# A change to a kernel

A Trainium2 kernel in raw Bass. Each change is traced through the code before it is run; then its result is given, and at the end why.

## The inputs

From the reference program:

~~~python
D_MODEL = 2048
BATCH = 1
SEQ = 256
DEPTH = 1
HEAD_DIM = 128
ATTN_WIDTH = 3 * D_MODEL // 4
N_ATTN_HEADS = ATTN_WIDTH // HEAD_DIM
ATTN_GROUPS = ((128, 1), (512, 4), (2048, 16))
N_GROUPS = len(ATTN_GROUPS)
HEADS_PER_GROUP = N_ATTN_HEADS // N_GROUPS
ATTN_OUT_WIDTH = HEADS_PER_GROUP * HEAD_DIM
BAND = 128
ROPE_THETA = 10000.0
POOL_WIDTH = D_MODEL // 4
POOL_WINDOWS = (2, 4, 8, 16)
POOL_GROUP = POOL_WIDTH // len(POOL_WINDOWS)
IN_WIDTH = 3 * ATTN_WIDTH + POOL_WIDTH + 2 * D_MODEL
PEER_HEADS = 8
PEER_QUERY_DIM = 256
PEER_HALF = PEER_QUERY_DIM // 2
PEER_N_KEYS = 128
PEER_N_EXPERTS = PEER_N_KEYS * PEER_N_KEYS
PEER_TOPK = 16
PEER_CHUNK = 128
EPS = 1e-6
CTX_LEN = 256
GRID_W = 64
DA_HEADS = 8
DA_HALF = HEAD_DIM // 2
MLA_HEADS = 8
MLA_NOPE = 128
MLA_ROPE = 64
MLA_V = 128
Q_RANK = 384
KV_RANK = 256
ROPE_DIM = 64
ROPE_BASE = 10000.0
D_FF = 5632
CONV_W = 3
N_MOD = 6
Q_BLOCK = 128
DA_WIDTH = DA_HEADS * HEAD_DIM
MLA_WIDTH = MLA_HEADS * MLA_V
def setup_inputs(seed=0):
    out = dict(first_inputs(seed))
    for name, value in second_inputs(seed + 1).items():
        if name != "x":
            out[name + "_2"] = value
    return out
def setup_inputs(seed=0):
    import zlib
    import numpy as np
    out = dict(_drawn_inputs(seed))
    spreads = {}
    factors = {'ada_b': 3.513,
     'norm1_g': 8.0,
     'pool_scale': 3.372,
     'norm2_g': 6.858,
     'final_g': 2.877,
     'norm1_w_2': 7.817,
     'q_norm_w_2': 8.0,
     'kv_norm_w_2': 8.0,
     'w_uq_2': 3.122,
     'lambda_q1_2': 4.538,
     'lambda_q2_2': 8.0,
     'lambda_k2_2': 8.0,
     'subln_w_2': 17.28,
     'norm2_w_2': 3.768,
     'conv_b_2': 8.0}
    for name, (base, spread) in spreads.items():
        noise = np.random.default_rng([zlib.crc32(name.encode()), seed]).standard_normal(out[name].shape)
        drawn = base * np.exp(spread * noise) if base else spread * noise
        out[name] = jnp.asarray(drawn.astype(out[name].dtype))
    for name, factor in factors.items():
        out[name] = (out[name] * factor).astype(out[name].dtype)
    return out
~~~

## The kernel

This version passes the check below. Parts that the changes do not touch are left out, as marked.

~~~python
from contextlib import ExitStack
import numpy as np
import concourse.bass as bass
from concourse import mybir
ALU = mybir.AluOpType
ACT = mybir.ActivationFunctionType
AX = mybir.AxisListType.X
F32 = mybir.dt.float32
F32R = mybir.dt.float32r
U32 = mybir.dt.uint32
BF16 = mybir.dt.bfloat16
P = 128
T = 256
D = 2048
KC = D // P
# ... lines 16 to 26 left out
EH = 8
TOPK = 16
# ... lines 29 to 34 left out
CTX = 256
TA = CTX + T
H2 = 8
SM_DA = 64 ** -0.5
SM_MLA = 192 ** -0.5
LAMBDA_INIT = 0.8 - 0.6
FF = 5632 // P
RING = 4
BANKS = 4
U = 8
PIECES = 4
APART = 64 / 1024
DEEP = 2 * PIECES
# ... lines 48 to 50 left out
ROW_SLOT = [r % 2 for r in range(14)] + [j % 4 for j in range(26)] + [(3, 0, 1)[j % 3] for j in range(12)] + \
# ... lines 52 to 59 left out
PB = 4
# ... lines 61 to 68 left out
OUTS = {}
# ... lines 70 to 73 left out
    OUTS[_name] = _t
    _t += _n
MIX_AFTER = 35
SPLIT, USED = {}, {}
# ... lines 78 to 83 left out
    SPLIT[_name], USED[_name] = _t, _n
# ... lines 85 to 103 left out
NORM_AT = {n[0]: i for i, n in enumerate(NORMS)}
ADDED = KC - 2
# ... lines 106 to 113 stand in the diff
        return sum(max(1, n[1] // 4) for n in ahead)
    if what == "scaled":
        return sum(n[1] for n in ahead)
    return sum(n[1] for n in ahead if n[4])
class Chain:
    def __init__(self, eng, sem):
        self.eng, self.sem, self.n, self.turn = eng, sem, 0, None
# ... lines 121 to 123 left out
    def sync(self):
        if self.turn is None:
            self.eng.wait_ge(self.sem, self.n)
        else:
            base, i, per = self.turn
            self.eng.wait_ge(self.sem, i * per + (base + self.n))
# ... lines 130 to 135 left out
    def leave(self, turns):
        base, _, per = self.turn
        assert self.n == per, (self.n, per)
        self.n, self.turn = base + per * turns, None
def build_program(nc, A, out):
    with ExitStack() as ctx:
        def sb(name, shape, dt=F32):
            return ctx.enter_context(nc.sbuf_tensor(name, shape, dt))
        def sem(name):
            return ctx.enter_context(nc.semaphore(name))
        hT = sb("hT", [P, KC, T])
# ... lines 147 to 149 left out
        mod1 = sb("mod1", [P, 96])
        mod2 = sb("mod2", [P, 96])
        modc = sb("modc", [P, 32])
        modt = sb("modt", [P, 16])
        coef = sb("coef", [P, KC])
        coef_f = sb("coef_f", [P, 2 * KC])[:, 0:KC]
        rs = sb("rs", [P, TA])
# ... lines 157 to 163 left out
        ring_low = nc.alloc_sbuf_tensor_at("ring_low", [P, RING, D], F32R, offset=nc.lookup_mloc("ring").addr)[:]
        def split_room(name, kb, *shape):
            return nc.alloc_sbuf_tensor_at(name, [P, *shape], F32R, offset=arena_at + int(kb * 1024))[:]
        ps = ctx.enter_context(nc.psum_tensor("ps", [P, 8, 512], F32))
        gates_dram = nc.dram_tensor("gates_scratch", (NG, P, NBLK, 16 * BLK), F32, kind="Internal").ap()
        def room(kb, *shape, dt=F32):
            n = int(np.prod(shape))
            at = int(kb * 256)
# ... lines 172 to 182 left out
        def vc(name):
            return vec[:, VEC[name][0]:VEC[name][1]]
        ada0 = [room(16 + 8 * j, D) for j in range(4)]
        X = room(0, KC, T)
        qk = room(16, 24, T)
        v1 = room(40, 2, HEADS * P)
        ga = room(52, KC, T)
# ... lines 190 to 200 left out
        sq1 = room(52, KC, T)
        XL1, XH1 = split_room("x_low_1", 52, KC, T), split_room("x_high_1", 68, KC, T)
        W1 = split_room("w_parts_1", 84 + APART, DEEP, PB * P)
        GH, GL = split_room("merged_high", 0, KC, T), split_room("merged_low", 16, KC, T)
        WO = split_room("w_parts_out", 32 + APART, DEEP, PB * P)
# ... lines 206 to 209 left out
        halves = cb[:, 1, :].bitcast(BF16).rearrange("p (a h j k) -> p a h j k", a=2, h=EH, j=TOPK)
# ... lines 211 to 218 left out
        XF = ada[:, :, :].rearrange("p a (b c) -> p (a b) c", c=T)
# ... lines 220 to 235 left out
        XL, XH = split_room("x_low", 0, KC, T), split_room("x_high", 16, KC, T)
        ATH, ATL = split_room("at_high", 32, 16, T), split_room("at_low", 48, 16, T)
        G = room(64, NBLK, 16 * BLK)
        WP = split_room("w_parts", 80 + APART, DEEP, PB * P)
        junk = ps[:, 4:8, :].rearrange("p a b -> p (a b)")
        gl = room(99.5, 2, T)
        sq_h, sq_g = room(0, KC, T), room(64, KC, T)
        ctxT = room(16, KC, T)
        sq_ctx = room(32, KC, T)
        X2 = nc.alloc_sbuf_tensor_at("x2", [P, KC, TA], F32, offset=arena_at + 81 * 1024)[:]
        X2L, X2H = split_room("x2_low", 81, KC, TA), split_room("x2_high", 49, KC, TA)
        W2 = split_room("w_parts_2", 113 + APART, DEEP, PB * P)
        q2 = room(0, H2, T)
# ... lines 249 to 296 left out
        acc_full = sem("acc_full")
# ... lines 298 to 334 left out
        merged = sem("merged")
# ... lines 336 to 338 left out
        root_ready = sem("root_ready")
        root_first = sem("root_first")
# ... lines 341 to 346 stand in the diff
        topf_ready = sem("topf_ready")
        ids_spread = sem("ids_spread")
# ... lines 349 to 377 left out
        lo_ready = sem("lo_ready")
        piece_used = sem("piece_used")
        xh_ready = sem("xh_ready")
        xl_ready = sem("xl_ready")
# ... lines 382 to 384 left out
        def _(sp):
# ... lines 386 to 421 left out
            first = OUTS["peer"] + 1 - RING
# ... lines 423 to 426 left out
            first = OUTS["q2"] + 1 - RING
# ... lines 428 to 440 left out
            first = OUTS["up"] + 1 - RING
# ... lines 442 to 456 left out
        def _(pool_e):
# ... lines 458 to 497 left out
            pool_e.wait_ge(acc_full, OUTS["peer"] + 32 * (TURNS - 1) + 16)
            pool_e.dma_start(ctxT, A["ctx"]).then_inc(ctx_in, 16)
        @block.scalar
        def _(act):
            ch = Chain(act, act_done)
            def act_fn(*a, **k):
                return nc.scalar.activation(*a, **k)
            def norm(name, src, sqd, dst, shift=None, cols=T, high_to=None, also_high=None):
# ... lines 506 to 510 left out
                act_fn(rs[:, 0:cols], rs[:, 0:cols], ACT.Sqrt).then_inc(std_ready, 1)
                if shift is not None:
                    for k in range(n):
                        act.wait_ge(scaled, before(name, "scaled") + k + 1)
                        act_fn(dst[:, k, :] if high_to is None else high_to[:, k, :], dst[:, k, :], ACT.Identity,
                               bias=shift[:, k:k + 1]).then_inc(shifted, 1)
                if also_high is not None:
                    act.wait_ge(shifted, before(name, "shifted") + n)
                    for b in range(4):
                        act_fn(also_high[:, 4 * b:4 * b + 4, :], dst[:, 4 * b:4 * b + 4, :], ACT.Copy)\
                            .then_inc(xh_ready, 1)
            def square(dst, src, **k):
                act_fn(dst, src, ACT.Square, **k).then_inc(sq_ready, 1)
            def root(name, **k):
                act.wait_ge(mean_ready, RUN[name] + 1)
# ... lines 526 to 540 stand in the diff
                    used, full = at_free(stage_name, i, per, u, j)
                    if fresh:
                        pass
                    elif full is None:
                        act.wait_ge(piece_used, used)
                    else:
                        act.wait_ge(acc_full, full)
                    m = (pieces * u + j) % DEEP
                    act_fn(parts[:, m, 0:w], ring[:, slot, j * PB * P:j * PB * P + w], ACT.Copy)\
                        .then_inc(hi_ready, 1)
            def tile_in(name, i, per, u):
                act.wait_ge(w_slot[u % RING], i * (16 * per // RING) + 16 * ((TILES[name] + u) // RING + 1))
# ... lines 553 to 555 left out
            for b in range(4):
                act_fn(X[:, 4 * b:4 * b + 4, :], hT[:, 4 * b:4 * b + 4, :], ACT.Square).then_inc(squared, 1)
            act.wait_ge(var_ready, 1)
            act_fn(rs[:, 0:T], rs[:, 0:T], ACT.Sqrt).then_inc(std_ready, 1)
            act.wait_ge(gain_ready, 1)
            def x_chunk(k):
                act.wait_ge(a0_used, 2 * k + 2)
                ch.tick(act_fn(coef[:, k:k + 1], mod1[:, 16 + k:17 + k], ACT.Identity, scale=vc("norm1_g")[:, k:k + 1],
                               bias=coef_f[:, k:k + 1]))
# ... lines 565 to 567 left out
                act_fn(XH1[:, k, :], X[:, k, :], ACT.Copy).then_inc(x1_high, 1)
# ... lines 569 to 602 left out
            for k in range(36):
                o = OUTS["gate"] + k + (4 if k > MIX_AFTER else 0)
                act.wait_ge(acc_full, o + 1)
                if k < 4:
                    act_fn(pads[0][:, k, PAD:], ps[:, o % BANKS, 0:T], ACT.Copy).then_inc(acc_free, 1)
                else:
# ... lines 609 to 612 left out
                    to = ga[:, k - 4, :] if k < 20 else gb[:, k - 20, :]
                    act_fn(to, ps[:, o % BANKS, 0:T], ACT.Sigmoid).then_inc(acc_free, 1)
                if k == MIX_AFTER:
                    for g in range(4):
                        o = OUTS["gate"] + MIX_AFTER + 1 + g
                        act.wait_ge(acc_full, o + 1)
                        act_fn(pool[:, g, :], ps[:, o % BANKS, 0:T], ACT.Copy,
                               scale=vc("pool_scale")[:, g:g + 1]).then_inc(acc_free, 1)
                u = (k - 1) // 4
                if k % 4 == 1 and u < 8:
                    act.wait_ge(max_ready, u + 1)
                    s = sc1[:, :, 0:P * (u % 2 + 1)]
                    act_fn(s, s, ACT.Exp, bias=small[:, 0:1], accum_out=small[:, 1:2]).then_inc(exp_ready, 1)
                if k % 4 == 2 and u < 8:
# ... lines 627 to 630 left out
                    act_fn(pt1[:, 0:w], ps[:, 6:8, :].rearrange("p a b -> p (a b)")[:, 0:w], ACT.Copy)\
                        .then_inc(pt_copied, 1)
                if k % 4 == 0 and k:
                    u = k // 4 - 1
# ... lines 635 to 647 stand in the diff
                elif n < 18:
                    tile_in("wq", 0, 0, n - 16)
                    high(WP, "wq", 0, 0, n - 16, n - 16, fresh=True)
                else:
                    root_table()
                if n >= 3:
                    c = n - 3
# ... lines 655 to 661 stand in the diff
                       ps[:, 4 + h % 2, :].rearrange("p (t c k) -> p t c k", t=2, c=2), ACT.Copy)\
                    .then_inc(score_copied, 1)
            for n in range(16):
                if n + 2 < 16:
                    tile_in("wq", 0, 0, n + 2)
                    high(WP, "wq", 0, 0, n + 2, (n + 2) % RING)
                o = OUTS["wq"] + n
                act.wait_ge(acc_full, o + 1)
                act_fn(pq[:, n, :], ps[:, o % BANKS, 0:T], ACT.Copy).then_inc(acc_free, 1)
# ... lines 671 to 673 left out
            def hold(n):
                o = OUTS["ahead"] + n
                act.wait_ge(acc_full, o + 1)
                act_fn(held[:, n, :], ps[:, o % BANKS, 0:T], ACT.Gelu).then_inc(acc_free, 1)
            def spread(tb):
                act.wait_ge(topf_ready, tb + 1)
                for j in range(2):
                    act_fn(ids_wide[j], topf.rearrange("p (h s) k -> p h s k", s=2)[:, :, j, :].unsqueeze(3)
                           .broadcast_to([P, EH, TOPK, TOPK]), ACT.Copy).then_inc(ids_spread, 1)
# ... lines 683 to 724 left out
                            tile_in("first", 0, 0, u)
# ... lines 726 to 740 left out
                    tile_in("first", 0, 0, u + 1)
# ... lines 742 to 749 left out
            def gelu(i, u):
                act.wait_ge(acc_full, i * 32 + (OUTS["peer"] + u + 1))
# ... lines 752 to 772 left out
            peer_turn(TURNS - 1, last=True)
            root_table()
# ... lines 775 to 781 stand in the diff
            def out_copy(o, to, n=T):
                act.wait_ge(acc_full, o + 1)
                src = ps[:, o % BANKS, 0:n]
                if len(to.shape) == 3:
                    src = src.rearrange("p (a b) -> p a b", a=to.shape[1])
                return act_fn(to, src, ACT.Copy)
            def root_of(name, cols):
                act.wait_ge(var_ready, NORM_AT[name] + 1)
                act_fn(rs[:, 0:cols], rs[:, 0:cols], ACT.Sqrt).then_inc(std_ready, 1)
            for n in range(31):
# ... lines 792 to 812 left out
                elif name == "c2":
                    to = ckv[:, u, :] if u < 2 else kr if u == 2 else cq[:, u - 3, :]
# ... lines 815 to 826 left out
            for n in range(16):
                to = kn[:, n, :] if n < 8 else vm[:, :, (n - 8) * P:(n - 7) * P]
# ... lines 829 to 831 left out
            def stage_exp(u):
                two = u < 16
                act.wait_ge(max_ready, 8 + 1 + u + 1)
                for j in range(2 if two else 1):
                    c = 4 * (u % 3) + j
                    ins = act_fn(prob[u % 3][:, j, :], ps[:, 2 * (u % 3) + j, :], ACT.Exp,
                                 bias=small[:, c:c + 1], scale=SM_DA if two else SM_MLA,
# ... lines 839 to 855 left out
            for s in range(32 + 1):
# ... lines 857 to 862 left out
                if s in (17, 18):
                    four = slice(4 * (s - 17), 4 * (s - 17) + 4)
                    act.wait_ge(o_copied, 8 + 16)
                    act_fn(sq8[:, four, :], mix[:, four, :], ACT.Square).then_inc(sub_sq, 1)
# ... lines 867 to 869 left out
                if s in (28, 29):
                    four = slice(4 * (s - 28), 4 * (s - 28) + 4)
                    act.wait_ge(mixed, s - 27)
                    act_fn(MH[:, four, :], mix[:, four, :], ACT.Copy).then_inc(mix_high, 1)
# ... lines 874 to 876 left out
            for n in range(1, KC + 3):
# ... lines 878 to 885 left out
                if n >= 3:
                    c = n - 3
# ... lines 888 to 894 stand in the diff
                act_fn(gp[p % 2][:, 1:T + 1], ps[:, (OUTS["up"] + 2 * p) % BANKS, 0:T], ACT.Copy)\
                    .then_inc(g_row, 1)
# ... lines 897 to 933 left out
        def _(pe):
            mm = nc.tensor.matmul
# ... lines 936 to 944 left out
            def blocks(to, slot, n, moving, at=0):
# ... lines 946 to 959 left out
            def piece(to, parts, m, wait, slot, at, first, n, high, low, k_all):
                pe.wait_ge(lo_ready, wait)
                for b in range(n):
                    k = first + b
                    w_high = parts[:, m, b * P:(b + 1) * P]
                    w_low = ring_low[:, slot, (at + b) * P:(at + b + 1) * P]
                    mm(to, w_high, high(k), start=(k == 0), stop=False)
                    mm(to, w_high, low(k), start=False, stop=False)
                    ins = mm(to, w_low, high(k), start=False, stop=(k == k_all - 1))
                return ins
            def split_tile(name, i, per, u, to, parts, high, low, slot=None):
                for j in range(PIECES):
                    ins = piece(to, parts, (PIECES * u + j) % DEEP,
# ... lines 973 to 993 stand in the diff
                if last:
                    ins.then_inc(sum_ready, 1)
# ... lines 996 to 1003 stand in the diff
                    if u >= 2 and run not in SUMS_ADDED:
                        sum_squares(run, u - 2, u - 1, sq1)
                if run in SUMS_ADDED:
                    sum_added(run, sq1)
                for c in range(ADDED, KC):
                    sum_squares(run, c, c + 1, sq1, last=(c == KC - 1))
            def split_values(name, i, per, m, bank_of, parts, high, low, tbs, turn=0):
                for t in range(2):
                    u = 2 * m + t
                    for j in range(PIECES):
                        pe.wait_ge(lo_ready, i * (per * PIECES) + (16 + SPLIT[name] + PIECES * u + j + 1))
                        for tb in range(tbs):
                            to, tok = bank_of(tb), slice(tb * P, (tb + 1) * P)
                            for b in range(2):
                                k = 8 * t + 2 * j + b
                                cols = slice(b * 2 * P, (b + 1) * 2 * P)
                                w_high = parts[:, (PIECES * u + j) % DEEP, cols]
# ... lines 1021 to 1026 left out
                        ins.then_inc(piece_used if j < PIECES - 1 else acc_full, 1)
# ... lines 1028 to 1030 left out
            for k in range(KC):
                pe.wait_ge(x1_ready, k + 1)
                for j in range(PIECES):
                    pe.wait_ge(lo_ready, 16 + SPLIT["qk"] + PIECES * k + j + 1)
                    for t in range(PB):
                        u = PB * j + t
                        to, cols = ps[:, u // 2, (u % 2) * T:(u % 2 + 1) * T], slice(t * P, (t + 1) * P)
                        w_high = W1[:, (PIECES * k + j) % DEEP, cols]
# ... lines 1039 to 1091 left out
            for k in range(36):
                o = OUTS["gate"] + k + (4 if k > MIX_AFTER else 0)
                one(TILES["gate"] + k, o,
                    lambda s, b: blocks(ps[:, b, 0:T], s, KC, lambda c: X[:, c, :]).then_inc(acc_full, 1))
                if k == MIX_AFTER:
                    pe.wait_ge(pooled, 1)
                    for g in range(4):
                        o = OUTS["gate"] + MIX_AFTER + 1 + g
                        bank(o)
                        mm(ps[:, o % BANKS, 0:T], mixw[:, g, :], pads[2][:, g, PAD:], start=True, stop=True)\
                            .then_inc(acc_full, 1)
# ... lines 1103 to 1112 left out
            for t in range(8):
                src = attn if t % 2 == 0 else pool
                pe.wait_ge(w_slot[t % RING], 16 * ((TILES["branch"] + t) // RING + 1))
                for n in range(4):
# ... lines 1117 to 1125 stand in the diff
                    pe.wait_ge(score_copied, h - 1)
                for tb in range(2):
                    for j in range(2):
                        c = 2 * h + j
                        ins = mm(ps[:, 4 + h % 2, (2 * tb + j) * P:(2 * tb + j + 1) * P],
                                 pq[:, c, tb * P:(tb + 1) * P], keys[:, c, :], start=True, stop=True)
# ... lines 1132 to 1138 stand in the diff
                split_tile("wq", 0, 0, n, ps[:, o % BANKS, 0:T], WP, lambda k: XH[:, k, :], lambda k: XL[:, k, :])
                if n % 2 == 0 and n:
# ... lines 1141 to 1149 left out
            def ahead(u, ks=range(KC)):
                tile, o = TILES["ahead"] + u, OUTS["ahead"] + u
# ... lines 1152 to 1157 left out
                if ks[-1] == KC - 1:
                    ins.then_inc(acc_full, 1)
# ... lines 1160 to 1176 left out
            for u in range(16):
                bank(OUTS["first"] + u)
                for j in range(PIECES):
                    if u == 0:
                        pe.wait_ge(at_ready, PB * (j + 1) + TWO)
# ... lines 1182 to 1184 left out
                    ins.then_inc(piece_used if j < PIECES - 1 else acc_full, 1)
            def expert_tile(i, u):
                pe.wait_ge(acc_free, i * 32 + (OUTS["peer"] + u + 1))
                xh, xl = (XH, XL) if u < 16 else (ATH, ATL)
                for j in range(PIECES):
                    if u == 16:
                        pe.wait_ge(at_ready, i * 16 + (16 + PB * (j + 1) + TWO))
# ... lines 1192 to 1194 left out
                    ins.then_inc(piece_used if j < PIECES - 1 else acc_full, 1)
# ... lines 1196 to 1203 left out
            sum_added("a2", sq_h)
            sum_added("a2", sq_g, 5)
# ... lines 1206 to 1212 stand in the diff
                bank(OUTS["q2"] + u)
                split_tile("q2", 0, 0, u, ps[:, u % BANKS, 0:T], W2, x_high, x_low)
            pe.wait_ge(xl_ready, X_LOW["ctx"] + 4)
# ... lines 1216 to 1228 left out
            def turn_rope(n):
# ... lines 1230 to 1232 left out
                mm(ps[:, 4 + n % 2, 0:w], cst("perm2"), src, start=True, stop=True).then_inc(rotated, 1)
            for m in range(4):
                bank(OUTS["v2"] + 2 * m + 1)
                split_values("v2", 0, 0, m,
                             lambda tb: ps[:, (OUTS["v2"] + 2 * m + tb // 2) % BANKS, (tb % 2) * T:(tb % 2 + 1) * T],
                             W2, X2H, X2L, 4, turn=22)
# ... lines 1239 to 1304 left out
            for s in range(32 + 1):
# ... lines 1306 to 1311 left out
                if s in (19, 21):
# ... lines 1313 to 1316 left out
                    for j in range(2):
                        ins = mm(ps[:, 1 + 2 * j, :], ones, sq8[:, 4 * b + 2 * j:4 * b + 2 * j + 2, :],
                                 start=True, stop=True)
                    ins.then_inc(sub_sum, 1)
# ... lines 1321 to 1327 stand in the diff
                    for j in range(PIECES):
                        ins = piece(ps[:, (OUTS["up"] + u) % BANKS, 0:T], WF, (PIECES * u + j) % DEEP,
                                    i * (U * PIECES) + (16 + SPLIT["up"] + PIECES * u + j + 1),
                                    u % RING, PB * j, PB * j, PB, lambda k: XH[:, k, :], lambda k: XL[:, k, :], KC)
                        ins.then_inc(piece_used if j < PIECES - 1 else acc_full, 1)
# ... lines 1333 to 1336 left out
            def down_tiles(i, last=False):
                for n in range(4):
                    pe.wait_ge(acc_free, i * 4 + (OUTS["down"] + n + 1))
                    for p in range(12):
# ... lines 1341 to 1345 left out
                        ins.then_inc(piece_used if p < 11 else acc_full, 1)
# ... lines 1347 to 1354 left out
        def _(dve):
            ch = Chain(dve, dve_done)
            vv = nc.vector
            def ada_static(tile, to):
                r = tile - 32
                at = row_room[ROW_SLOT[r]]
# ... lines 1361 to 1374 left out
            def gain_of(scale, g):
                ch.link(vv.scalar_tensor_tensor(coef[:], scale, 1.0, g, ALU.add, ALU.mult))
            def mean(name):
                dve.wait_ge(sum_ready, RUN[name] + 1)
                vv.tensor_scalar(rs[:, 0:T], ps[:, 4, 0:T], 1.0 / D, EPS, ALU.mult, ALU.add).then_inc(mean_ready, 1)
            def invert(name):
                dve.wait_ge(root_ready, RUN[name] + 1)
                ch.link(vv.reciprocal(rs[:, 0:T], rs[:, 0:T]))
            def add_squares(name, c, ready, *squares):
                dve.wait_ge(sq_ready, SQUARES[name] + ready)
                for sqd in squares:
                    ins = vv.tensor_tensor(sqd[:, 0, :], sqd[:, 0, :], sqd[:, c, :], ALU.add)
                    if c == ADDED - 1:
                        ins.then_inc(squares_added, 1)
                    else:
# ... lines 1390 to 1413 stand in the diff
            dve.sem_inc(a_free, TWO)
            dve.sem_inc(at_ready, TWO)
            dve.sem_inc(g_copied, OHB)
            dve.sem_inc(g_full, OHB)
            def low(parts, ready, u, slot, n=PIECES * PB, pieces=PIECES):
                for j in range(pieces):
                    w = min(PB, n - PB * j) * P
                    m = (pieces * u + j) % DEEP
                    cols = slice(j * PB * P, j * PB * P + w)
# ... lines 1423 to 1434 stand in the diff
                    r = 2 * k + j
                    dve.wait_ge(a0_slot[r % 4], 16 * (r // 4 + 1))
                    vv.tensor_tensor_reduce(ada0[r % 4], ada0[r % 4], cb[:, 0, :], 1.0, 0.0, ALU.mult, ALU.add,
                                            mod1[:, 16 * j + k:16 * j + k + 1]).then_inc(a0_used, 1)
# ... lines 1439 to 1445 left out
            vv.tensor_scalar(rs[:, 0:T], ps[:, 4, 0:T], 1.0 / D, EPS, ALU.mult, ALU.add).then_inc(var_ready, 1)
            dve.wait_ge(std_ready, 1)
            ch.link(vv.reciprocal(rs[:, 0:T], rs[:, 0:T]))
            def scale_x(b):
                vv.tensor_tensor(X[:, 4 * b:4 * b + 4, :], hT[:, 4 * b:4 * b + 4, :],
                                 rs[:, 0:T].unsqueeze(1).broadcast_to([P, 4, T]), ALU.mult).then_inc(scaled_x, 1)
# ... lines 1452 to 1477 left out
            at = 40
# ... lines 1479 to 1493 left out
            def pool_rows():
# ... lines 1495 to 1497 left out
                for level in range(4):
                    to = pads[1 + level % 2]
# ... lines 1500 to 1511 left out
            for u in range(8):
# ... lines 1513 to 1531 left out
                for _ in range(GATE_ROWS[u] - 2):
                    ada_static(at, mod1[:, at:at + 1])
# ... lines 1534 to 1541 stand in the diff
                    vv.tensor_tensor(g[:, c, :], g[:, c, :], ps[:, o % BANKS, 0:T], ALU.mult).then_inc(acc_free, 1)
                if t % 2:
                    c = 4 * (t // 2)
# ... lines 1545 to 1552 stand in the diff
                dve.wait_ge(a_slot[slot], a_wait + 16 * (m // 2 + 1))
                if r < 8 and r % 2 == 0:
                    ch.link(vv.tensor_tensor_reduce(junk, ada[:, slot, :], cb[:, 1, :], 1.0, 0.0, ALU.mult,
                                                    ALU.add, modt[:, 12 + m:13 + m]))
                else:
                    vv.tensor_tensor_reduce(ada[:, slot, :], ada[:, slot, :], cb[:, 0, :], 1.0, 0.0,
                                            ALU.mult, ALU.add, modt[:, m:m + 1]).then_inc(a_free, 1)
            def keep_rows(a_wait, at4, at8):
                dve.wait_ge(a_free, a_wait)
                ch.tick(vv.tensor_copy(mod2[:, at4], modt[:, 0:4]))
# ... lines 1563 to 1571 stand in the diff
                                            ALU.mult, ALU.add).then_inc(acc_free, 1)
                    if n == 1:
                        dve.wait_ge(c_silu, 3)
                    row_of_next(n - 1, junk_wo, 16 * TWO_SLOTS)
# ... lines 1576 to 1582 stand in the diff
                    ins = vv.max(to_v[:, r, 0:8], rows[:, r, :])
                ch.link(ins)
# ... lines 1585 to 1606 left out
            for tb in range(2):
                half = slice(tb * KC, (tb + 1) * KC)
                vv.tensor_copy(topf, topi[:, half, :]).then_inc(topf_ready, 1)
# ... lines 1610 to 1660 left out
            def low_of_first(b):
                four = slice(4 * b, 4 * b + 4)
# ... lines 1663 to 1750 left out
            dve.wait_ge(sum_ready, RUN["a2"] + 1)
            ch.link(vv.tensor_scalar(rs[:, T:2 * T], ps[:, 4, 0:T], 1.0 / D, EPS, ALU.mult, ALU.add))
# ... lines 1753 to 1759 stand in the diff
                rope(n, 12 + n, 4 + n % 2, src, w, rope2[0][:, 0:m, :], rope2[1][:, 0:m, :],
                     both("cos2", m), both("sin2", m))
            def to_next(c):
                vv.scalar_tensor_tensor(hT[:, c, :], hT[:, c, :], vc("final_g")[:, c:c + 1], rs[:, T:2 * T],
# ... lines 1764 to 1827 left out
            def mix_low(b):
                four = slice(4 * b, 4 * b + 4)
# ... lines 1830 to 1838 left out
            for s in range(32):
# ... lines 1840 to 1849 left out
                if s in (24, 25):
                    four = slice(4 * (s - 24), 4 * (s - 24) + 4)
# ... lines 1852 to 1855 left out
                if s in (26, 27):
                    four = slice(4 * (s - 26), 4 * (s - 26) + 4)
# ... lines 1858 to 1867 left out
            for n in range(1, 17):
                low(WO2 if n < 15 else WF, SPLIT["wo2"] + PIECES * (n + 1) + 1, n + 1, (n + 1) % RING)
                c, o = n - 1, OUTS["wo2"] + n - 1
                dve.wait_ge(acc_full, o + 1)
                vv.scalar_tensor_tensor(hT[:, c, :], ps[:, o % BANKS, 0:T], mod2[:, 32 + c:33 + c], hT[:, c, :],
                                        ALU.mult, ALU.add).then_inc(acc_free, 1)
# ... lines 1874 to 1877 left out
            ch.sync()
            dve.sem_inc(conv_ready, TWO)
# ... lines 1880 to 1886 stand in the diff
                g, c = gp[p % 2], gc[p % 2]
                dve.wait_ge(g_row, i * 4 + (p + 1))
                ch.link(vv.tensor_scalar(c, g[:, 1:T + 1], cw[:, 1, f], vc("conv_b_2")[:, f], ALU.mult, ALU.add))
                ch.link(vv.scalar_tensor_tensor(c, g[:, 0:T], cw[:, 0, f], c, ALU.mult, ALU.add))
                vv.scalar_tensor_tensor(c, g[:, 2:T + 2], cw[:, 2, f], c, ALU.mult, ALU.add)\
                    .then_inc(conv_ready, 1)
            def hidden(i, p):
# ... lines 1894 to 1896 left out
                dve.wait_ge(acc_full, i * U + (o + 1))
# ... lines 1898 to 1953 left out
def constants():
# ... lines 1955 to 1979 left out
    low = p % 32 < 16
# ... lines 1981 to 2046 left out
~~~

## The check

Each version is built for the chip and then run in the instruction-level simulator with its race detector on. The run must end, and the outputs must be finite and agree with the reference within bounds. A version can fail by a data race, a semaphore race, a deadlock, NaN or inf, wrong values, a read of memory that it has not written, or a refusal by the build. The simulator fills memory that was never written with NaN and refuses most reads of bytes that still belong to an earlier tile.

## Change 1, to the kernel above

~~~diff
--- before.py
+++ after.py
@@ -106,8 +106,12 @@
 SUMS_ADDED = {"a2": 2, "b2": 3, "f2": 4}
 RUN = {"b1": 0, "a2": 1, "ctx": 2, "b2": 3, "f2": 4}
 SQUARES = {"b1": 0, "a2": KC, "ctx": 3 * KC, "b2": 3 * KC + 4, "f2": 4 * KC + 4}
-X_LOW = {"b1": 8, "a2": 12, "ctx": 16, "b2": 24}
-X_HIGH = {"b1": 8, "a2": 12, "ctx": 16, "b2": 20}
+X_LOW = {"b1": 8, "a2": 16, "ctx": 24, "b2": 32}
+X_HIGH = {"b1": 8, "a2": 16, "ctx": 24, "b2": 28}
+UNITS = {"b1": 0, "a2": 8, "ctx": 16, "b2": 20}
+X_BY_DVE = (3, 7, 11, 15)
+X_OF_ACT = {"b1": 0, "a2": 12, "ctx": 24, "b2": 40}
+X_OF_DVE = {"b1": 0, "a2": 4, "b2": 8}
 def before(name, what):
     ahead = NORMS[:NORM_AT[name]]
     if what == "squares":
@@ -341,6 +345,7 @@
         unit_ready = sem("unit_ready")
         squares_added = sem("squares_added")
         x_ready = sem("x_ready")
+        x_of_dve = sem("x_of_dve")
         final_ready = sem("final_ready")
         score_ready = sem("score_ready")
         score_copied = sem("score_copied")
@@ -526,15 +531,20 @@
                 act_fn(rs[:, 0:T], rs[:, 0:T], ACT.Sqrt, **k).then_inc(root_ready, 1)
             def root_table():
                 act_fn(small[:, 15:16], cst("ones")[:, 0:1], ACT.Sqrt)
-            def shift_high(name, z, x, xh, gain, shift, blocks=range(4)):
-                at = KC * RUN[name]
+            def shift_high(name, z, x, xh, gain, shift, blocks, n=4, skip=()):
                 for b in blocks:
-                    act.wait_ge(unit_ready, at // 4 + b + 1)
-                    for k in range(4 * b, 4 * b + 4):
-                        act_fn(x[:, k, :], z[:, k, :], ACT.Identity, bias=shift[:, k:k + 1],
-                               scale=gain[:, k:k + 1]).then_inc(x_ready, 1)
-                    act.wait_ge(x_ready, at + 4 * b + 4)
-                    act_fn(xh[:, 4 * b:4 * b + 4, :], x[:, 4 * b:4 * b + 4, :], ACT.Copy).then_inc(xh_ready, 1)
+                    act.wait_ge(unit_ready, UNITS[name] + b + 1)
+                    for k in range(n * b, n * b + n):
+                        if k not in skip:
+                            act_fn(x[:, k, :], z[:, k, :], ACT.Identity, bias=shift[:, k:k + 1],
+                                   scale=gain[:, k:k + 1]).then_inc(x_ready, 1)
+                    end = n * b + n
+                    act.wait_ge(x_ready, X_OF_ACT[name] + sum(k not in skip for k in range(end)))
+                    if end - 1 in skip:
+                        act.wait_ge(x_of_dve, X_OF_DVE[name] + sum(k in skip for k in range(end)))
+                    act_fn(xh[:, n * b:n * b + n, :], x[:, n * b:n * b + n, :], ACT.Copy).then_inc(xh_ready, 1)
+            def shift_high_pairs(name, z, x, xh, gain, shift):
+                shift_high(name, z, x, xh, gain, shift, range(KC // 2), 2, X_BY_DVE)
             def high(parts, stage_name, i, per, u, slot, n=PIECES * PB, pieces=PIECES, fresh=False):
                 for j in range(pieces):
                     w = min(PB, n - PB * j) * P
@@ -635,13 +645,20 @@
                     act.wait_ge(o_ready, u + 1)
                     act_fn(attn[:, u // 2, (u % 2) * P:(u % 2 + 1) * P], ps[:, 7, 256:384], ACT.Copy)\
                         .then_inc(o_copied, 1)
+            def merged_high(b):
+                act.wait_ge(merged, b + 1)
+                act_fn(GH[:, 4 * b:4 * b + 4, :], ga[:, 4 * b:4 * b + 4, :], ACT.Copy).then_inc(xh_ready, 1)
+            merged_high(0)
+            merged_high(1)
             act.wait_ge(c2_in, 32)
             act_fn(cb[:, 0, :], cb[:, 0, :], ACT.Silu).then_inc(c_silu, 1)
             act_fn(cb[:, 1, :], cb[:, 1, :], ACT.Silu).then_inc(c_silu, 1)
-            for b in range(4):
-                act.wait_ge(merged, b + 1)
-                act_fn(GH[:, 4 * b:4 * b + 4, :], ga[:, 4 * b:4 * b + 4, :], ACT.Copy).then_inc(xh_ready, 1)
-            for n in range(KC + 3):
+            merged_high(2)
+            for n in range(2):
+                tile_in("wo", 0, 0, n)
+                high(WO, "wo", 0, 0, n, n, fresh=True)
+            merged_high(3)
+            for n in range(2, KC + 3):
                 if n < 16:
                     tile_in("wo", 0, 0, n)
                     high(WO, "wo", 0, 0, n, n % RING)
@@ -655,7 +672,7 @@
                     act.wait_ge(acc_free, BANKS + OUTS["wo"] + c + 1)
                     square(sq1[:, c, :], hT[:, c, :])
             root("b1")
-            shift_high("b1", sq1, XF, XH, coef, mod1[:, 48:64])
+            shift_high_pairs("b1", sq1, XF, XH, coef, mod1[:, 48:64])
             def score_out(h):
                 act.wait_ge(score_ready, h + 1)
                 act_fn(score.rearrange("p (t c) k -> p t c k", t=2)[:, :, 2 * h:2 * h + 2, :],
@@ -775,7 +792,7 @@
             squares_of(KC - 1)
             root("a2", scale=1.0 / D)
             act_fn(rs[:, T:2 * T], rs[:, T:2 * T], ACT.Sqrt).then_inc(root_first, 1)
-            shift_high("a2", sq_h, X2[:, :, CTX:], X2H[:, :, CTX:], coef_f, mod2[:, 0:KC])
+            shift_high_pairs("a2", sq_h, X2[:, :, CTX:], X2H[:, :, CTX:], coef_f, mod2[:, 0:KC])
             act.wait_ge(ctx_in, 16)
             for b in range(4):
                 square(sq_ctx[:, 4 * b:4 * b + 4, :], ctxT[:, 4 * b:4 * b + 4, :])
@@ -888,7 +905,7 @@
                     act.wait_ge(acc_free, BANKS + OUTS["wo2"] + c + 1)
                     square(sq1[:, c, :], hT[:, c, :])
             root("b2")
-            shift_high("b2", sq1, X, XH, coef, mod2[:, 48:64])
+            shift_high_pairs("b2", sq1, X, XH, coef, mod2[:, 48:64])
             def gate_row(i, p):
                 act.wait_ge(acc_full, i * U + (OUTS["up"] + 2 * p + 1))
                 act.wait_ge(conv_ready, i * 4 + (p + TWO - 1))
@@ -973,21 +990,30 @@
                                 i * (per * PIECES) + (16 + SPLIT[name] + PIECES * u + j + 1),
                                 u % RING if slot is None else slot, PB * j, PB * j, PB, high, low, KC)
                     ins.then_inc(piece_used if j < PIECES - 1 else acc_full, 1)
-            def split_pair(name, i, per, parts, to, high, low, x_low):
+            def split_pair(name, i, per, parts, to, high, low, x_low, halves=1):
                 for j in range(PIECES):
-                    pe.wait_ge(xl_ready, x_low + j + 1)
                     for t in range(2):
                         if j == 0:
                             bank(OUTS[name] + t)
-                        ins = piece(to[t], parts, PIECES * t + j,
-                                    i * (per * PIECES) + (16 + SPLIT[name] + PIECES * t + j + 1),
-                                    t, PB * j, PB * j, PB, high, low, KC)
-                        if j == PIECES - 1:
-                            ins.then_inc(acc_full, 1)
-                        elif t == 0:
-                            ins.then_inc(piece_used, 1)
-                        elif j == PIECES - 2:
-                            ins.then_inc(piece_used, PIECES - 1)
+                        pe.wait_ge(lo_ready, i * (per * PIECES) + (16 + SPLIT[name] + PIECES * t + j + 1))
+                    n = PB // halves
+                    for half in range(halves):
+                        pe.wait_ge(xl_ready, x_low + halves * j + half + 1)
+                        for t in range(2):
+                            for b in range(n * half, n * half + n):
+                                k = PB * j + b
+                                w_high = parts[:, PIECES * t + j, b * P:(b + 1) * P]
+                                mm(to[t], w_high, high(k), start=(k == 0), stop=False)
+                                mm(to[t], w_high, low(k), start=False, stop=False)
+                                ins = mm(to[t], ring_low[:, t, k * P:(k + 1) * P], high(k), start=False,
+                                         stop=(k == KC - 1))
+                            if half == halves - 1:
+                                if j == PIECES - 1:
+                                    ins.then_inc(acc_full, 1)
+                                elif t == 0:
+                                    ins.then_inc(piece_used, 1)
+                                elif j == PIECES - 2:
+                                    ins.then_inc(piece_used, PIECES - 1)
             def sum_squares(name, c, ready, sqd, b=4, last=False):
                 pe.wait_ge(sq_ready, SQUARES[name] + ready)
                 ins = mm(ps[:, b, 0:T], ones, sqd[:, c, :], start=(c == 0), stop=(c == KC - 1))
@@ -996,8 +1022,8 @@
             def sum_added(name, sqd, b=4):
                 pe.wait_ge(squares_added, SUMS_ADDED[name])
                 mm(ps[:, b, 0:T], ones, sqd[:, 0, :], start=True, stop=False)
-            def split_summed(name, parts, high, low, run):
-                for u in range(16):
+            def split_summed(name, parts, high, low, run, first=0):
+                for u in range(first, 16):
                     bank(OUTS[name] + u)
                     split_tile(name, 0, 0, u, ps[:, (OUTS[name] + u) % BANKS, 0:T], parts,
                                lambda k: high[:, k, :], lambda k: low[:, k, :])
@@ -1117,9 +1143,9 @@
                     o = OUTS["branch"] + 4 * t + n
                     bank(o)
                     blocks(ps[:, o % BANKS, 0:T], t, 4, lambda c: src[:, c, :], at=4 * n).then_inc(acc_full, 1)
-            pe.wait_ge(merged, 4)
-            pe.wait_ge(xl_ready, 4 + 4)
-            split_summed("wo", WO, GH, GL, "b1")
+            split_pair("wo", 0, 0, WO, [ps[:, (OUTS["wo"] + t) % BANKS, 0:T] for t in range(2)],
+                       lambda k: GH[:, k, :], lambda k: GL[:, k, :], 4)
+            split_summed("wo", WO, GH, GL, "b1", 2)
             def keys_of(h):
                 pe.wait_ge(acc_free, BANKS + OUTS["wq"] + 2 * h + 2)
                 if h >= 2:
@@ -1132,7 +1158,7 @@
                 ins.then_inc(score_ready, 1)
             pe.wait_ge(keys_in, 16)
             split_pair("wq", 0, 0, WP, [ps[:, (OUTS["wq"] + t) % BANKS, 0:T] for t in range(2)],
-                       lambda k: XH[:, k, :], lambda k: XL[:, k, :], X_LOW["b1"])
+                       lambda k: XH[:, k, :], lambda k: XL[:, k, :], X_LOW["b1"], 2)
             for n in range(2, 16):
                 o = OUTS["wq"] + n
                 bank(o)
@@ -1206,7 +1232,7 @@
             for c in range(ADDED, KC):
                 sum_both(c)
             x_high, x_low = (lambda k: X2H[:, k, CTX:]), (lambda k: X2L[:, k, CTX:])
-            split_pair("q2", 0, 0, W2, [ps[:, t, 0:T] for t in range(2)], x_high, x_low, X_LOW["a2"])
+            split_pair("q2", 0, 0, W2, [ps[:, t, 0:T] for t in range(2)], x_high, x_low, X_LOW["a2"], 2)
             for c in range(KC):
                 sum_squares("ctx", c, c // 4 + 1, sq_ctx, last=(c == KC - 1))
             for u in range(2, 8):
@@ -1321,7 +1347,7 @@
             pe.wait_ge(xl_ready, X_LOW["ctx"] + 4 + 4)
             split_summed("wo2", WO2, MH, ML, "b2")
             split_pair("up", 0, 0, WF, [ps[:, (OUTS["up"] + t) % BANKS, 0:T] for t in range(2)],
-                       lambda k: XH[:, k, :], lambda k: XL[:, k, :], X_LOW["b2"])
+                       lambda k: XH[:, k, :], lambda k: XL[:, k, :], X_LOW["b2"], 2)
             def up_tiles(i, first):
                 for u in range(first, U):
                     pe.wait_ge(acc_free, i * U + (OUTS["up"] + 2 * (u // 2) + 2))
@@ -1390,24 +1416,26 @@
                         ch.tick(ins)
                 if c < ADDED - 1:
                     ch.sync()
-            def unit(src, z, b):
-                four = slice(4 * b, 4 * b + 4)
-                vv.tensor_tensor(z[:, four, :], src[:, four, :], rs[:, 0:T].unsqueeze(1).broadcast_to([P, 4, T]),
+            def unit(src, z, b, n=4):
+                some = slice(n * b, n * b + n)
+                vv.tensor_tensor(z[:, some, :], src[:, some, :], rs[:, 0:T].unsqueeze(1).broadcast_to([P, n, T]),
                                  ALU.mult).then_inc(unit_ready, 1)
-            def x_low(name, x, xh, xl, b):
-                four = slice(4 * b, 4 * b + 4)
+            def x_low(name, x, xh, xl, b, n=4):
+                some = slice(n * b, n * b + n)
                 dve.wait_ge(xh_ready, X_HIGH[name] + b + 1)
-                vv.tensor_tensor(xl[:, four, :], x[:, four, :], xh[:, four, :].bitcast(F32), ALU.subtract)\
+                vv.tensor_tensor(xl[:, some, :], x[:, some, :], xh[:, some, :].bitcast(F32), ALU.subtract)\
                     .then_inc(xl_ready, 1)
-            def split_unit(name, src, z, x, xh, xl):
-                unit(src, z, 0)
-                unit(src, z, 1)
-                x_low(name, x, xh, xl, 0)
-                unit(src, z, 2)
-                x_low(name, x, xh, xl, 1)
-                unit(src, z, 3)
-                x_low(name, x, xh, xl, 2)
-                x_low(name, x, xh, xl, 3)
+            def split_unit(name, src, z, x, xh, xl, gain, shift):
+                for m in range(KC // 2 + 2):
+                    if m < KC // 2:
+                        unit(src, z, m, 2)
+                        k = 2 * m + 1
+                        if k in X_BY_DVE:
+                            dve.wait_ge(unit_ready, UNITS[name] + m + 1)
+                            vv.tensor_scalar(x[:, k, :], z[:, k, :], gain[:, k:k + 1], shift[:, k:k + 1], ALU.mult,
+                                             ALU.add).then_inc(x_of_dve, 1)
+                    if m >= 2:
+                        x_low(name, x, xh, xl, m - 2, 2)
             dve.sem_inc(acc_free, BANKS)
             dve.sem_inc(lo_ready, 16)
             dve.sem_inc(piece_used, PIECES - 1)
@@ -1423,12 +1451,6 @@
                     dve.wait_ge(hi_ready, ready + j)
                     vv.tensor_tensor(ring_low[:, slot, cols], ring[:, slot, cols], parts[:, m, 0:w].bitcast(F32),
                                      ALU.subtract).then_inc(lo_ready, 1)
-            def lows(x, xh, xl, ahead):
-                for b in range(4):
-                    c = slice(4 * b, 4 * b + 4)
-                    dve.wait_ge(xh_ready, ahead + b + 1)
-                    vv.tensor_tensor(xl[:, c, :], x[:, c, :], xh[:, c, :].bitcast(F32), ALU.subtract)\
-                        .then_inc(xl_ready, 1)
             dve.wait_ge(c_silu, 1)
             def rows(k):
                 for j in range(2):
@@ -1534,8 +1556,15 @@
                     at += 1
             dve.wait_ge(a_free, 2 + 64)
             ch.link(vv.tensor_tensor(mod1[:, 32:96], mod1[:, 32:96], vc("ada_b")[:, 32:96], ALU.add))
+            gain_of(mod1[:, 64:80], vc("norm2_g"))
+            def merged_low(b):
+                c = slice(4 * b, 4 * b + 4)
+                dve.wait_ge(xh_ready, 4 + b + 1)
+                vv.tensor_tensor(GL[:, c, :], ga[:, c, :], GH[:, c, :].bitcast(F32), ALU.subtract).then_inc(xl_ready, 1)
             for t in range(8):
                 g = ga if t % 2 == 0 else gb
+                if t >= 6:
+                    low(WO, SPLIT["wo"] + PIECES * (t - 6) + 1, t - 6, t - 6)
                 for n in range(4):
                     o, c = OUTS["branch"] + 4 * t + n, 4 * (t // 2) + n
                     dve.wait_ge(acc_full, o + 1)
@@ -1545,8 +1574,9 @@
                     dve.wait_ge(acc_free, BANKS + OUTS["branch"] + 4 * (t + 1))
                     vv.tensor_tensor(ga[:, c:c + 4, :], ga[:, c:c + 4, :], gb[:, c:c + 4, :], ALU.add)\
                         .then_inc(merged, 1)
-            gain_of(mod1[:, 64:80], vc("norm2_g"))
-            lows(ga, GH, GL, 4)
+                if t >= 2 and t % 2 == 0:
+                    merged_low(t // 2 - 1)
+            merged_low(3)
             def row_of_next(r, junk, a_wait):
                 m = r // 2 if r < 8 else r - 4
                 slot = m % 2
@@ -1563,9 +1593,8 @@
                 ch.tick(vv.tensor_copy(mod2[:, at8], modt[:, 4:12]))
                 ch.link(vv.tensor_copy(modc[:, at4], modt[:, 12:16]))
             for n in range(17):
-                for t in ((0, 1) if n == 0 else (n + 1,)):
-                    low(WO if t < 16 else WP, SPLIT["wo"] + PIECES * t + 1, t, t % RING)
                 if n:
+                    low(WO if n < 15 else WP, SPLIT["wo"] + PIECES * (n + 1) + 1, n + 1, (n + 1) % RING)
                     c, o = n - 1, OUTS["wo"] + n - 1
                     dve.wait_ge(acc_full, o + 1)
                     vv.scalar_tensor_tensor(hT[:, c, :], ps[:, o % BANKS, 0:T], mod1[:, 32 + c:33 + c], hT[:, c, :],
@@ -1576,7 +1605,7 @@
             dve.wait_ge(acc_free, BANKS + OUTS["wq"])
             mean("b1")
             invert("b1")
-            split_unit("b1", hT, sq1, XF, XH, XL)
+            split_unit("b1", hT, sq1, XF, XH, XL, coef, mod1[:, 48:64])
             keep_rows(TWO + 64 + 12, slice(0, 4), slice(32, 40))
             def best(to_v, to_i, rows, n):
                 for r in range(n):
@@ -1753,7 +1782,7 @@
             vv.scalar_tensor_tensor(rs[:, 0:T], rs[:, T:2 * T], EPS * D, ps[:, 5, 0:T], ALU.mult, ALU.add)\
                 .then_inc(mean_ready, 1)
             invert("a2")
-            split_unit("a2", hT, sq_h, X2[:, :, CTX:], X2H[:, :, CTX:], X2L[:, :, CTX:])
+            split_unit("a2", hT, sq_h, X2[:, :, CTX:], X2H[:, :, CTX:], X2L[:, :, CTX:], coef_f, mod2[:, 0:KC])
             def turn_rope(n):
                 src, w = rope_step(n)
                 m = w // T
@@ -1880,7 +1909,7 @@
             dve.wait_ge(acc_free, BANKS + OUTS["up"])
             mean("b2")
             invert("b2")
-            split_unit("b2", hT, sq1, X, XH, XL)
+            split_unit("b2", hT, sq1, X, XH, XL, coef, mod2[:, 48:64])
             cw = vc("conv_w_2").rearrange("p (j f) -> p j f", j=3)
             def conv(i, p):
                 f = bass.ds(i * 4 + p, 1)
~~~

### Trace

1. Hunks in order.
- Tables: X_LOW, X_HIGH rebased; UNITS, X_BY_DVE, X_OF_ACT, X_OF_DVE new.
- Semaphore x_of_dve.
- ACT shift_high: pair blocks, skipped chunks, wait on x_of_dve.
- ACT: merged_high spread around the Silus, wo tiles 0 and 1 fresh and early; three norms (b1, a2, b2) by pairs.
- PE: split_pair with halves; split_summed with first; wo starts with a pair; merged wait removed; halves=2 for wq, q2, up.
- DVE: unit, x_low take n; split_unit by pairs with a tensor_scalar; lows removed; gain_of moved up; merged_low and low(WO) inside the branch loop; n == 0 lows removed.

2. Are the bases right? xh_ready: merged_high waits come to 4+4 = 8 before b1; b1 adds 8 (16), a2 adds 8 (24), ctx adds 4 (28). X_HIGH is 8, 16, 24, 28. For xl_ready the same runs give 16 and 24, then ctx 4 and the mix parts 4, hence 32. `X_LOW["ctx"] + 4 + 4` in the wo2 wait agrees. unit_ready: 8, 16, then 4 for ctx, 20. x_ready: ACT makes 12 in b1, 12 in a2, 16 in ctx: 12, 24, 40. x_of_dve: 4 and 8. All agree with the tables, given the four blocks of ctx that the old table implied.

3. shift_high_pairs by hand for b1. b=0: unit_ready 1, k=0,1 on ACT, x_ready 2, copy. b=1: k=2 on ACT, 3 skipped; x_ready 3; end-1 = 3 is in skip, so x_of_dve 1. b=7: k=14 on ACT, x_ready 12, x_of_dve 4. On DVE m=1: unit(1), self wait unit_ready 2, tensor_scalar for k=3, increment. m=2 runs unit(2), then x_low(0) waiting for xh_ready 9. Does ACT need anything behind that wait? For xh 9 it needs only unit 1. At m=9, x_low(7) needs xh 16, which needs unit 8 and x_of_dve 4, both already issued. No cycle.

4. Is the tensor_scalar legal and ordered? Its operands are fp32 in SBUF, with two [P,1] pointer scalars of one dtype, as the Trainium skill's vector page demands. z[k] was just written by the same engine; that page says DRAIN does not protect a read after write, but `dve.wait_ge(unit_ready, UNITS[name] + m + 1)` does. coef and mod1 come from `ch.link` lines before the norm. x_low reads x[3] only after xh_ready, which ACT raised after waiting for x_of_dve.

5. What lay under x before DVE writes it? b1: XF is the ada buffer, 16 chunks of T equal to two rows of D. Its last rows were consumed by DVE's own reductions, each behind a_slot, and the self wait orders those writes. a2: DVE writes X2 chunks 3, 7, 11, 15, at 88, 96, 104 and 112 KiB, over G and WP. `sum_ready` follows all PE work and root_ready follows all earlier ACT work. b2: X and XL share 0 to 16 KiB; x_low there is in place on its own pair, after ACT's copy, and chunk k=3 is written before x_low(1). Rows do not mix.

6. split_pair with halves=2: xl waits are x_low + 2j + half + 1, so 9 to 16 for b1; a pair chunk q covers k = 2q, 2q+1, and k = 4j + 2 half + {0,1}. Matches. ring_low at k*P equals the former (PB*j+b)*P. Increments only on the last half: t=0 gives 1 for j=0,1,2; t=1 gives 3 at j=2; total 6 as for two plain tiles. Tile 2, piece 0 overwrites part 0 after count 1, which is tile 0's piece 0. Tile 3, piece 0 wants count 4, reached only after j=2 of both tiles. The last pieces hang on acc_full. Sound. Start flags occur once per bank, and the two tiles sit in different banks, so first_mm clearing does not touch the partner.

7. wo pair: xl waits 5 to 8, four chunks each, k=4j..4j+3. The removed `pe.wait_ge(merged, 4)` and GH visibility: GL(b) needs xh_ready, raised by ACT after GH(b). Ordered through DVE. split_summed from u=2 keeps the sums from c=0 at u=2; `if u >= 2` never fired earlier, so nothing is lost.

8. Can the branch loop deadlock? DVE t=1 gives merged 1; t=2 ends with merged_low(0), xh 5: ACT merged_high(0) is ready. t=3 merged 2; t=4 ends with xh 6: ready. t=5 merged 3. t=6 begins with low(WO, tile 0), needing hi_ready from ACT: ACT has passed merged_high(0), (1), the Silus (c2_in), merged_high(2) with merged 3, then tile_in wo 0. That slot is 0, last read by branch tile 4, already evacuated by DVE. t=7 needs wo 1, slot 1, branch tile 5: also evacuated. merged_high(3) comes after both highs; DVE gives merged 4 at the end of t=7 and only then runs merged_low(3). No printed cycle. One dependence stays open: the sync engine's wait before loading wo 0 is left out. Were it stricter than branch tile 4, say output 29 of the branch, PE could not reach it with 24 freed and four banks. The lines are not printed, nor is c2_in's issue, so nothing is concluded.

9. Do the earlier writes hit live data? GL spans 16 to 32 KiB and WO 32 to 48 KiB plus 64 bytes; underneath are qk (16 to 40) and v1 (40 to 52). Attention is finished before branch outputs exist. attn, filled while qk and v1 are still in use, cannot share them sensibly; pool is written at k=35 and its place is left out. ga begins at 52, clear. `fresh=True` drops at_free for the first eight parts; WO has no earlier PE reader, so only the old qk/v1 readers count, and merged orders those.

10. DVE lows afterwards: n=1 does tile 2, n=14 tile 15, n=15 tile 16 with WP, n=16 tile 17. The same sequence of lo_ready as before. ACT's loop from n=2 continues the same hi_ready sequence, and squares still start at n=3.

11. gain_of moved before the branch: mod1 64:80 was just linked, and norm1's use of coef ended before the gate outputs. Nothing printed uses coef between. Also merged_low(b) reads ga of a finished block while the loop writes the next.

12. Removed names: `lows` has no printed caller left, and shift_high lost its default for blocks; ctx callers are left out. The old parameter would have been pointless unless ctx passed it explicitly. Some risk of a build error remains there.

13. Weighing: every printed count and order closes. The riskiest new access is the GL write during branch matmuls, which `dve.wait_ge(xh_ready, 4 + b + 1)` and the life of qk close as far as printed; next is the early wait for wo 0. The forecast is a pass, with a deadlock through the unprinted weight loads as the main alternative.

Verdict before the run: it passes the check (chance of passing: 77 in 100).

### Result

The version passed the check. It also gave the right result on a Trainium2 chip.

## Why change 1 passed

A near version failed with a semaphore race:

~~~text
SemaphoreRace: Activation (I-2068) waits for semaphore $156 x_ready >= 2, which can be met by Activation (I-2065) (incremented it to 1), Activation (I-2066) (incremented it to 2) and also by Activation (I-2065) (incremented it to 1), DVE (I-30501) (incremented it to 3): on hardware the wait may pass after either.
~~~

From that version to this one:

~~~diff
--- before.py
+++ after.py
@@ -111,4 +111,6 @@
 UNITS = {"b1": 0, "a2": 8, "ctx": 16, "b2": 20}
 X_BY_DVE = (3, 7, 11, 15)
+X_OF_ACT = {"b1": 0, "a2": 12, "ctx": 24, "b2": 40}
+X_OF_DVE = {"b1": 0, "a2": 4, "b2": 8}
 def before(name, what):
     ahead = NORMS[:NORM_AT[name]]
@@ -344,4 +346,5 @@
         squares_added = sem("squares_added")
         x_ready = sem("x_ready")
+        x_of_dve = sem("x_of_dve")
         final_ready = sem("final_ready")
         score_ready = sem("score_ready")
@@ -530,5 +533,4 @@
                 act_fn(small[:, 15:16], cst("ones")[:, 0:1], ACT.Sqrt)
             def shift_high(name, z, x, xh, gain, shift, blocks, n=4, skip=()):
-                at = KC * RUN[name]
                 for b in blocks:
                     act.wait_ge(unit_ready, UNITS[name] + b + 1)
@@ -537,5 +539,8 @@
                             act_fn(x[:, k, :], z[:, k, :], ACT.Identity, bias=shift[:, k:k + 1],
                                    scale=gain[:, k:k + 1]).then_inc(x_ready, 1)
-                    act.wait_ge(x_ready, at + n * b + n)
+                    end = n * b + n
+                    act.wait_ge(x_ready, X_OF_ACT[name] + sum(k not in skip for k in range(end)))
+                    if end - 1 in skip:
+                        act.wait_ge(x_of_dve, X_OF_DVE[name] + sum(k in skip for k in range(end)))
                     act_fn(xh[:, n * b:n * b + n, :], x[:, n * b:n * b + n, :], ACT.Copy).then_inc(xh_ready, 1)
             def shift_high_pairs(name, z, x, xh, gain, shift):
@@ -1429,5 +1434,5 @@
                             dve.wait_ge(unit_ready, UNITS[name] + m + 1)
                             vv.tensor_scalar(x[:, k, :], z[:, k, :], gain[:, k:k + 1], shift[:, k:k + 1], ALU.mult,
-                                             ALU.add).then_inc(x_ready, 1)
+                                             ALU.add).then_inc(x_of_dve, 1)
                     if m >= 2:
                         x_low(name, x, xh, xl, m - 2, 2)
~~~

The riskiest place is the count that lets ACT copy a pair into `xh`. For b1, pair 0, ACT writes chunks 0 and 1 and waits for `x_ready` 2. Meanwhile DVE may already write chunk 3: its `tensor_scalar` waits only for its own `unit_ready` 2 and for nothing that ACT did to chunk 1. The first wait on ACT's copies, `x_low` of pair 0, comes at m = 2, after chunk 3.

In the near version DVE's instruction also ended in `.then_inc(x_ready, 1)`, and ACT waited for `at + n * b + n`, which is 2. Chunk 0 plus DVE's chunk could meet it with chunk 1 not yet complete, so the Copy could read an unfinished chunk 1. The message names these increments: I-2065 and I-2066, or I-2065 and DVE's I-30501, which is chunk 3 by the order of the code (likely).

The passing version gives DVE `x_of_dve`. ACT waits on `x_ready` for `X_OF_ACT[name] + sum(k not in skip ...)`, which ACT's own increments alone can meet, and adds the `x_of_dve` wait where `end - 1 in skip`: count 1 at pair 1, 4 at pair 7. Each semaphore has one incrementing engine in these pair blocks. The rule behind the message: an increment that a wait does not count, but that is large enough to stand in for one that it counts, must be ordered after the wait or after the increments that the wait counts; DVE's increment for chunk 3 was ordered after neither.

The trace in hindsight. The forecast was right. Steps 2 and 3 decided it: they counted `x_ready` 2, 3, 12 and `x_of_dve` 1, 4 correctly. They showed that the values add up, but did not ask which increments could meet a wait, the risk that the near version shows; step 13 ranked the GL write and the wo load as riskiest instead.

Step 5 is loose where it puts all four X2 chunks over `G` and `WP`: `WP` ends 64 bytes past 96 KiB, so the chunks at 104 and 112 KiB lie beyond it, and the size of `G` is left out. Steps 8, 9 and 12 rested on left-out lines: the load of wo 0 and the `c2_in` DMA, the places of `attn` and `pool`, and the ctx callers of `shift_high`. The pass settles that the build accepts those callers and that no deadlock or race was found there. The correct chip run shows one good run.

To carry over. When work that feeds one counted semaphore is divided between two engines, ask of each wait whether the other engine's later increment can stand in for a missing one; matching totals do not answer that.
